# A change to a kernel

A Trainium2 kernel in raw Bass. Each change is traced through the code before it is run; then its result is given, and at the end why.

## The inputs

From the reference program:

~~~python
D_MODEL = 1024
BATCH = 1
SEQ = 256
DEPTH = 1
D_MIX = D_MODEL
GLA_HEADS = 4
GLA_HEAD_V = (D_MIX // 2) // GLA_HEADS
GLA_HEAD_K = GLA_HEAD_V // 2
GLA_GATE_RANK = 16
GLA_GATE_TAU = 16.0
GLA_CHUNK = 64
MOBA_HEADS = 4
MOBA_HEAD_DIM = (D_MIX - GLA_HEADS * GLA_HEAD_V) // MOBA_HEADS
MOBA_BLOCK = 256
MOBA_TOPK = 3
MOBA_QUERY_GROUP = 8
ROPE_THETA = 10000.0
D_FF = -(-8 * D_MODEL // (3 * 256)) * 256
EPS = 1e-6
GLA_QK = GLA_HEADS * GLA_HEAD_K
GLA_V = GLA_HEADS * GLA_HEAD_V
MOBA_W = MOBA_HEADS * MOBA_HEAD_DIM
IN_SIZES = (GLA_QK, GLA_QK, GLA_V, GLA_V, GLA_GATE_RANK, MOBA_W, MOBA_W, MOBA_W)
IN_OFFSETS = tuple(int(o) for o in np.cumsum((0,) + IN_SIZES))
D_IN_PROJ = IN_OFFSETS[-1]
kernel_name = "hymba_gla_moba_hybrid_block"
_drawn_inputs = setup_inputs
def setup_inputs(seed: int = 0) -> dict:
    key = jax.random.key(seed)
    ks = jax.random.split(key, 16)
    f32 = jnp.float32
    nrm = lambda k, shape, fan: jax.random.normal(k, shape, f32) * (fan ** -0.5)
    gain = lambda k, shape: 1.0 + 0.02 * jax.random.normal(k, shape, f32)
    x = jax.random.normal(ks[0], (BATCH, SEQ, D_MODEL), f32)
    offsets = jax.random.randint(ks[1], (BATCH, 1), 0, 1024, dtype=jnp.int32)
    positions = (offsets + jnp.arange(SEQ, dtype=jnp.int32)[None, :]).astype(jnp.int32)
    return {
        "x": x,
        "positions": positions,
        "norm1_gain": gain(ks[2], (DEPTH, D_MODEL)),
        "w_in": nrm(ks[3], (DEPTH, D_MODEL, D_IN_PROJ), D_MODEL),
        "w_gate_up": nrm(ks[4], (DEPTH, GLA_GATE_RANK, GLA_QK), GLA_GATE_RANK),
        "b_gate": 0.1 * jax.random.normal(ks[5], (DEPTH, GLA_QK), f32),
        "gla_out_gain": gain(ks[6], (DEPTH, GLA_HEAD_V)),
        "moba_out_gain": gain(ks[7], (DEPTH, MOBA_HEAD_DIM)),
        "w_out": nrm(ks[8], (DEPTH, D_MIX, D_MODEL), D_MIX),
        "norm2_gain": gain(ks[9], (DEPTH, D_MODEL)),
        "w_ffn_gate": nrm(ks[10], (DEPTH, D_MODEL, D_FF), D_MODEL),
        "w_ffn_up": nrm(ks[11], (DEPTH, D_MODEL, D_FF), D_MODEL),
        "w_ffn_down": nrm(ks[12], (DEPTH, D_FF, D_MODEL), D_FF),
        "final_norm_gain": gain(ks[13], (D_MODEL,)),
    }
def setup_inputs(seed=0):
    import zlib
    import numpy as np
    out = dict(_drawn_inputs(seed))
    spreads = {}
    factors = {'b_gate': 3.565,
     'gla_out_gain': 7.518,
     'moba_out_gain': 4.533,
     'norm2_gain': 4.757,
     'final_norm_gain': 2.75}
    for name, (base, spread) in spreads.items():
        noise = np.random.default_rng([zlib.crc32(name.encode()), seed]).standard_normal(out[name].shape)
        drawn = base * np.exp(spread * noise) if base else spread * noise
        out[name] = __import__('jax').numpy.asarray(drawn.astype(out[name].dtype))
    for name, factor in factors.items():
        out[name] = (out[name] * factor).astype(out[name].dtype)
    return out
~~~

## The kernel

This version passes the check below. Parts that the changes do not touch are left out, as marked.

~~~python
from contextlib import ExitStack
import numpy as np
import concourse.bass as bass
from concourse import mybir
P = 128
SEQ, D = 256, 1024
T = SEQ // P
KC = D // P
HEADS = 4
DV = 128
DK = 64
PAIRS = HEADS // 2
MID = P // 2
RANK = 16
TAU = 16.0
QK = HEADS * DK
W = HEADS * DV
HALF = DV // 2
# ... lines 19 to 21 left out
GQK, GV, GR, LOW, MQ, MK, MV = np.cumsum([0, 2 * QK, W, W, RANK, W, W]).tolist()
# ... lines 23 to 32 left out
LOW_COPIES = [P, KC, P // (2 * RANK), RANK]
SCALE = float(DV) ** -0.5
# ... lines 35 to 42 left out
NORM1_ROW, NORM2_ROW, GLA_ROW, MOBA_ROW, GAIN_ROWS = 0, KC, 2 * KC, 2 * KC + 1, 2 * KC + 2
TWO_PI_BITS, TWO_PI_SCALE = 0x6487ED5110B4611A62633145C, 96
def two_pi_parts(n):
    rest, parts = TWO_PI_BITS, []
    for _ in range(n):
        grain = 1 << max(rest.bit_length() - 12, 0)
        part = rest // grain * grain
        parts.append(float(part) / 2.0 ** TWO_PI_SCALE)
        rest -= part
    return parts
def phase_unit(j):
    return PHASE0 + 3 * j - (1 if j else 0)
def fill(u):
    return u // RAW + (1 if u % RAW >= EARLY else 0)
def build_block(nc, x, positions, norm1_gain, w_in, w_gate_up, b_gate, gla_out_gain, moba_out_gain,
                w_out, norm2_gain, w_ffn_gate, w_ffn_up, w_ffn_down, final_norm_gain, inv_freq, out):
# ... lines 59 to 62 left out
    with ExitStack() as ctx:
        def sb(name, shape, dt=f32):
            return ctx.enter_context(nc.sbuf_tensor(name, [P, *shape], dt))
        def sem(name):
            return ctx.enter_context(nc.semaphore(name))
        acc = ctx.enter_context(nc.psum_tensor("acc", [P, 4, 512], f32))
        aux = ctx.enter_context(nc.psum_tensor("aux", [P, 4, 512], f32))
        raw = sb("raw", [RAW, UNIT])
        w_hi = sb("w_hi", [RING, UNIT], f32r)
        w_lo = sb("w_lo", [RING, UNIT], f32r)
        x_sb = sb("x_sb", [T, D])
        aT_hi = sb("aT_hi", [KC, SEQ], f32r)
        aT_lo = sb("aT_lo", [KC, SEQ], f32r)
# ... lines 76 to 84 stand in the diff
        one = sb("one", [1])
        minus_half = sb("minus_half", [2 * HEADS])
        gains = sb("gains", [GAIN_ROWS])
# ... lines 88 to 94 stand in the diff
        ss_f = sb("ss_f", [len(X3_PARTS)])
        ms_f = sb("ms_f", [len(X3_PARTS)])
        ms = sb("ms", [3, T])
        rstd = sb("rstd", [3, T])
        ss_h = sb("ss_h", [2, 2 * HEADS])
# ... lines 100 to 102 left out
        lowT = sb("lowT", [SEQ])
        qdT = sb("qdT", [PAIRS, 2, SEQ])
        kiT = sb("kiT", [PAIRS, SEQ])
        qcT = sb("qcT", [PAIRS, P])
        state = sb("state", [HEADS, DV])
# ... lines 108 to 110 left out
        gv = sb("gv", [T, W])
        mv = sb("mv", [T, W])
        reuse_a = sb("reuse_a", [1024])
        reuse_b = sb("reuse_b", [1024])
        reuse_c = sb("reuse_c", [1536])
        reuse_d = sb("reuse_d", [1024])
        reuse_e = sb("reuse_e", [2048])
        reuse_f = sb("reuse_f", [2048])
        gate_bias = mv[:, 0, W - QK:W]
        rot_tmp = mv[:, :, 0:HEADS * HALF].rearrange("p t (h d) -> p t h d", h=HEADS)
        low_w = w_hi[:, RING - 1, 0:KC * P].rearrange("p (k r w n) -> p k r w n", k=KC, w=2, n=RANK)
# ... lines 122 to 127 stand in the diff
        gain_f = reuse_a[:, :]
        gqk = reuse_a[:, :].rearrange("p (t n) -> p t n", t=T)
# ... lines 130 to 135 stand in the diff
        squares = reuse_c[:, 0:1024]
        silu_g = reuse_c[:, 0:512].rearrange("p (t n) -> p t n", t=T)
        hidden = reuse_c[:, 512:1024].rearrange("p (t n) -> p t n", t=T)
        out_sb = reuse_e[:, :].rearrange("p (t n) -> p t n", t=T)
        m_raw = reuse_d[:, :].rearrange("p (t h d) -> p t h d", t=T, h=HEADS)
        o_moba = m_raw
        m_flat = reuse_d[:, :].rearrange("p (t n) -> p t n", t=T)
        m_rot = reuse_e[:, :].rearrange("p (w t h d) -> p w t h d", w=2, t=T, h=HEADS)
        s_0 = reuse_e[:, 0:512].rearrange("p (h k) -> p h k", h=HEADS)
        s_1 = reuse_e[:, 512:1536].rearrange("p (h k) -> p h k", h=HEADS)
        mT = reuse_f[:, :].rearrange("p (w h s) -> p w h s", w=2, h=HEADS)
# ... lines 147 to 153 stand in the diff
        bias_loaded = sem("bias_loaded")
        first_loaded = [sem(f"first_loaded_{n}") for n in range(4 * EARLY)]
        warm_built = sem("warm_built")
        row0_hi_ready = sem("row0_hi_ready")
        up_zeroed = sem("up_zeroed")
        up_loaded = sem("up_loaded")
        pos_loaded = sem("pos_loaded")
        freq_loaded = sem("freq_loaded")
# ... lines 162 to 167 stand in the diff
        consts_built = sem("consts_built")
        ident_built = sem("ident_built")
        pool_seq = sem("pool_seq")
        act_seq = sem("act_seq")
        dve_seq = sem("dve_seq")
        gains_in_psum = sem("gains_in_psum")
        gains_ready = sem("gains_ready")
# ... lines 175 to 181 left out
        low_in_psum = sem("low_in_psum")
# ... lines 183 to 198 left out
        log_a_ready = sem("log_a_ready")
# ... lines 200 to 246 left out
        out1_left_ready = sem("out1_left_ready")
        out1_right_ready = sem("out1_right_ready")
        block = ctx.enter_context(nc.Block())
        @block.sync
        def _(sp):
# ... lines 252 to 263 stand in the diff
                    sp.dma_start(dst, src).then_inc(raw_loaded[slot], 16)
            def rows_unit(slot, w, row, n_rows, col, width):
                buf = raw[:, slot, :].rearrange("p (k n) -> p k n", k=n_rows)
                half = n_rows // 2
                load_unit(slot, [(buf[:, h * half:(h + 1) * half, :],
                                  w[row + h * half * P:row + (h + 1) * half * P, col:col + width]
                                  .rearrange("(k p) n -> p k n", p=P)) for h in range(2)])
            def gate_up_unit(slot, j, h):
                buf = raw[:, slot, :].rearrange("p (k w n) -> p k w n", k=4, w=2)
                rows = slice(4 * P * h, 4 * P * (h + 1))
                load_unit(slot, [(buf[:, :, g, :], w[0, rows, bass.ds(j * FF, FF)].rearrange("(k p) n -> p k n", p=P))
                                 for g, w in enumerate((w_ffn_gate, w_ffn_up))])
            def down_unit(slot, j):
                buf = raw[:, slot, :].rearrange("p (k n) -> p k n", k=2)
                load_unit(slot, [(buf[:, k, :], w_ffn_down[0, bass.ds(j * FF + k * P, P), :]) for k in range(2)])
            def raw_free(u):
                if isinstance(u, int) and u < RAW + EARLY:
                    sp.wait_ge(first_lo_ready, 4 * (u - RAW + 1))
# ... lines 282 to 288 stand in the diff
                                     (GLA_ROW, 1, gla_out_gain), (MOBA_ROW, 1, moba_out_gain)):
                sp.dma_start(other_rows[row - KC:row - KC + n_rows, :], src).then_inc(rows_loaded, 16)
            sp.wait_ge(up_zeroed, 1)
            for n in range(2):
                sp.dma_start(w_up[n * RANK:(n + 1) * RANK, :], w_gate_up[0]).then_inc(up_loaded, 16)
            sp.dma_start(gate_bias, b_gate.to_broadcast([P, QK])).then_inc(bias_loaded, 16)
# ... lines 295 to 310 left out
            sp.wait_ge(x2_ready, 2 * T)
            sp.dma_start(gain_f, final_norm_gain.unsqueeze(0).to_broadcast([P, D])).then_inc(gain_f_loaded, 16)
            with sp.Fori(0, LOOPED) as i:
# ... lines 314 to 318 left out
            for ready, t, cols in ((out0_left_ready, 0, slice(0, 512)), (out0_right_ready, 0, slice(512, D)),
                                   (out1_left_ready, 1, slice(0, SHARE))):
                sp.wait_ge(ready, 1)
                sp.dma_start(out[0, t * P:(t + 1) * P, cols], out_sb[:, t, cols]).then_inc(out_stored, 16)
            sp.wait_ge(out_stored, 16 * 2 * T)
        @block.gpsimd
        def _(pool):
            n_seq = [0]
            def then(ins):
                n_seq[0] += 1
                ins.then_inc(pool_seq, 1)
                pool.wait_ge(pool_seq, n_seq[0])
            then(nc.gpsimd.memset(ident[:, :], 0.0))
            nc.gpsimd.affine_select(out=ident[:, :], in_=ident[:, :], compare_op=ALU.not_equal, fill=1.0, base=0,
                                    pattern=[[-1, P]], channel_multiplier=1).then_inc(ident_built, 1)
            nc.gpsimd.memset(w_up[:, :], 0.0).then_inc(up_zeroed, 1)
            nc.gpsimd.memset(half_pi[:, :], float(np.pi / 2))
# ... lines 336 to 359 stand in the diff
                pool.wait_ge(ss_ready, norm * T + t + 1)
                then(nc.gpsimd.tensor_scalar(ms[:, norm, t:t + 1], ss[:, norm, t:t + 1], 1.0 / D, EPS, ALU.mult, ALU.add))
                nc.gpsimd.tensor_tensor(rstd[:, norm, t:t + 1], ms[:, norm, t:t + 1], minus_half[:, 0:1],
                                        ALU.pow).then_inc(rstd_ready, 1)
            pool.wait_ge(low_hi_ready, 1)
            nc.gpsimd.tensor_tensor(low_w[:, :, :, 1, :], low_raw[:, :, :].unsqueeze(2).to_broadcast(LOW_COPIES),
                                    low_w[:, :, :, 0, :].bitcast(f32), ALU.subtract).then_inc(low_lo_ready, 1)
# ... lines 367 to 369 left out
            nc.gpsimd.memset(reuse_b[:, :], 0.0).then_inc(a_zeroed, 1)
# ... lines 371 to 376 left out
            for n, (t, lo, hi) in enumerate(X3_PARTS):
                pool.wait_ge(x3_sums_ready, n + 1)
                then(nc.gpsimd.tensor_scalar(ms_f[:, n:n + 1], ss_f[:, n:n + 1], 1.0 / D,
# ... lines 380 to 384 left out
        def _(pe):
            def product(dst, k, t, right_hi, right_lo, first, last, left_hi=aT_hi, left_lo=aT_lo):
                tok = slice(t * P, (t + 1) * P)
                nc.tensor.matmul(dst, left_hi[:, k, tok], right_hi, start=first, stop=False)
                nc.tensor.matmul(dst, left_hi[:, k, tok], right_lo, start=False, stop=False)
                return nc.tensor.matmul(dst, left_lo[:, k, tok], right_hi, start=False, stop=last)
# ... lines 391 to 396 left out
            def warm_up(n):
                for _ in range(n):
                    nc.tensor.matmul(acc[:, 2, 0:SEQ], warm[:, 0:P], warm, start=True, stop=True)
            pe.wait_ge(warm_built, 1)
            warm_up(6)
            pe.wait_ge(ident_built, 1)
# ... lines 403 to 411 stand in the diff
                        last = nc.tensor.transpose(aux[:, bank, (k % 2) * SEQ + t * P:(k % 2) * SEQ + (t + 1) * P],
# ... lines 413 to 426 stand in the diff
                pe.wait_ge(xT_hi_ready, k + 1)
                pe.wait_ge(first_hi_ready, k) if k else pe.wait_ge(row0_hi_ready, 1)
                for t in range(T):
                    nc.tensor.matmul(acc[:, t, :], aT_hi[:, k, toks[t]], right_hi, start=k == 0, stop=False)
                pe.wait_ge(first_lo_ready, k + 1)
                for t in range(T):
                    nc.tensor.matmul(acc[:, t, :], aT_hi[:, k, toks[t]], right_lo, start=False, stop=False)
                pe.wait_ge(xT_lo_ready, k + 1)
                for t in range(T):
                    last = nc.tensor.matmul(acc[:, t, :], aT_lo[:, k, toks[t]], right_hi, start=False, stop=k == KC - 1)
                    if k == KC - 1 and t == 0:
# ... lines 438 to 440 left out
            def other_gains():
                pe.wait_ge(gains_ready, 1)
                pe.wait_ge(rows_loaded, 48)
                nc.tensor.transpose(aux[:, 3, 0:GAIN_ROWS - KC], other_rows[0:GAIN_ROWS - KC, :],
                                    ident[0:GAIN_ROWS - KC, 0:GAIN_ROWS - KC]).then_inc(gains_in_psum, 1)
            def gate_low():
                pe.wait_ge(low_hi_ready, 1)
                pe.wait_ge(low_lo_ready, 1)
                pe.wait_ge(xT_hi_ready, KC)
                pe.wait_ge(xT_lo_ready, KC)
                for k in range(KC):
                    left = w_hi[:, RING - 1, k * P:(k + 1) * P]
                    nc.tensor.matmul(aux[:, 2, 0:SEQ], left, aT_hi[:, k, :], start=k == 0, stop=False)
                    last = nc.tensor.matmul(aux[:, 2, 0:SEQ], left, aT_lo[:, k, :], start=False, stop=k == KC - 1)
                last.then_inc(low_in_psum, 1)
            def in_unit(u, midway=()):
# ... lines 457 to 460 left out
                for t in range(T):
                    for k in range(4):
                        last = product(acc[:, 2 * (b % 2) + t, :], 4 * h + k, t, *weights(u % RING, 512, k),
# ... lines 464 to 470 left out
            def transposes(bank, blocks):
                for n, src in enumerate(blocks):
                    last = nc.tensor.transpose(aux[:, bank, n * P:(n + 1) * P], src, ident[:, :])
                return last
            def logits():
                pe.wait_ge(lowT_ready, 1)
                pe.wait_ge(up_loaded, 32)
                for t in range(T):
                    last = nc.tensor.matmul(aux[:, 1, t * QK:(t + 1) * QK], lowT[:, t * P:(t + 1) * P], w_up[:, :], start=True, stop=True)
                last.then_inc(logits_in_psum, 1)
# ... lines 481 to 490 stand in the diff
                for bank, src in ((1, q_mid), (2, k_mid)):
                    transposes(bank, [src[:, t, pair * P:(pair + 1) * P] for pair in range(PAIRS)
                                      for t in range(T)]).then_inc(glaT_in_psum, 1)
                transposes(0, [q_cum[:, pair * P:(pair + 1) * P] for pair in range(PAIRS)]).then_inc(glaT_in_psum, 1)
            def moba_transposed(which):
# ... lines 496 to 504 left out
            def gla_scores():
                pe.wait_ge(glaT_by_act, 2)
                pe.wait_ge(glaT_by_dve, 1)
                for t in range(T):
                    tok = slice(t * P, (t + 1) * P)
                    for pair in range(PAIRS):
                        col = (t * PAIRS + pair) * P
                        for par in range(2):
                            rows = slice(par * DK, (par + 1) * DK)
                            last = nc.tensor.matmul(aux[:, 1 + par, col:col + P], kiT[rows, pair, tok],
                                                    qdT[rows, pair, par, tok], start=True, stop=True)
                last.then_inc(a_in_psum, 1)
            def moba_scores():
# ... lines 518 to 524 left out
                for h in range(HEADS):
                    last = nc.tensor.matmul(aux[:, 2 + h // 2, (h % 2) * SEQ:(h % 2 + 1) * SEQ], mT[:, 0, h, P:SEQ],
# ... lines 527 to 533 left out
            def moba_outputs():
# ... lines 535 to 537 left out
                for t, bank in ((0, 3), (1, 0)):
                    for h in range(HEADS):
                        for k in range(t + 1):
                            last = nc.tensor.matmul(aux[:, bank, h * DV:(h + 1) * DV], probT[:, t + k, h, :],
                                                    mv[:, k, h * DV:(h + 1) * DV], start=k == 0, stop=k == t)
                    last.then_inc(moba_in_psum, 1)
            def gla_updates():
# ... lines 545 to 553 stand in the diff
                pe.wait_ge(states_ready, 2)
                for t in range(T):
                    for h in range(HEADS):
                        cols = slice(h * DV, (h + 1) * DV)
                        last = nc.tensor.matmul(aux[:, 1 + t, cols], a_gla[:, t, h, :], gv[:, t, cols],
                                                start=True, stop=t == 0)
                        if t:
                            last = nc.tensor.matmul(aux[:, 1 + t, cols], qcT[:, h // 2, :], state[:, h, :],
# ... lines 562 to 569 left out
            def out_product(t, group, n):
                for k in range(4):
                    u = IN_UNITS + 2 * group + k // 2
                    last = product(acc[:, 2 * t + n, :], group * HEADS + k, t,
# ... lines 574 to 579 left out
            def x2_transposed(part):
                t, n = part // 2, part % 2
                pe.wait_ge(x2_ready, part + 1)
                transposes(X2T_BANKS[part], [x_sb[:, t, k * P:(k + 1) * P]
# ... lines 584 to 601 left out
            def down_part(slot, t, lo_col, hi_col, first=False, last=False, ks=(0, 1), stop=False):
                left = (aT_hi, aT_lo) if last else (pT_hi, pT_lo)
                n = lo_col // 512
                for k in ks:
                    ins = product(acc[:, 2 * t + n, lo_col - 512 * n:hi_col - 512 * n], k, t,
# ... lines 607 to 632 left out
            for k in range(KC):
# ... lines 634 to 658 left out
            for t in range(T):
                pe.wait_ge(x2T_hi_ready, (t + 1) * KC)
                pe.wait_ge(x2T_lo_ready, (t + 1) * KC)
# ... lines 662 to 688 left out
        @block.scalar
        def _(act):
            n_seq = [0]
            def then(ins):
                n_seq[0] += 1
# ... lines 694 to 699 stand in the diff
                act.wait_ge(raw_loaded[slot % RAW], fills * 32)
                if used is not None:
                    act.wait_ge(unit_used, used)
                nc.scalar.copy(w_hi[:, slot % RING, :], raw[:, slot % RAW, :]).then_inc(hi_ready, 1)
            def split(u):
                split_as(u, fill(u), u - RING + 1 if u >= RING else None)
            def sum_squares(norm, t):
                nc.scalar.activation(reuse_f[:, t * D:(t + 1) * D], x_sb[:, t, :], ACT.Square,
                                     accum_out=ss[:, norm, t:t + 1]).then_inc(ss_ready, 1)
            def take_block(b, dst):
                for t in range(T):
# ... lines 711 to 715 left out
                    nc.scalar.activation(dst[:, t], acc[:, 2 * (b % 2) + t, :], ACT.Copy,
                                         scale=rstd[:, 0, t:t + 1]).then_inc(block_ready, 1)
            def take_xT(chunks):
                for k in chunks:
                    act.wait_ge(xT_in_psum, k // 2 + 1)
                    nc.scalar.mul(aT_hi[:, k, :], aux[:, k // 2, (k % 2) * SEQ:(k % 2 + 1) * SEQ],
                                  gains[:, NORM1_ROW + k:NORM1_ROW + k + 1]).then_inc(xT_hi_ready, 1)
            def split_first(n):
                act.wait_ge(first_loaded[n], 16)
                cols = slice((n % 4) * 512, (n % 4 + 1) * 512)
                nc.scalar.copy(w_hi[:, n // 4, cols], raw[:, n // 4, cols]).then_inc(first_hi_ready, 1)
            act.wait_ge(gains_ready, 1)
            take_xT((0, 1))
            for n in range(1, KC):
                split_first(n)
                if n % 2:
                    take_xT((n + 1, n + 2) if n < KC - 1 else ())
            act.wait_ge(low_loaded, 16)
            nc.scalar.copy(low_w[:, :, :, 0, :], low_raw[:, :, :].unsqueeze(2).to_broadcast(LOW_COPIES)).then_inc(low_hi_ready, 1)
            split(2)
            for t in range(T):
                sum_squares(0, t)
# ... lines 738 to 743 stand in the diff
            nc.scalar.activation(soft, soft, ACT.Ln, bias=one[:, :]).then_inc(soft_ready, 1)
            act.wait_ge(angles_ready, 1)
            act.wait_ge(consts_built, 1)
            nc.scalar.activation(sin_t[:, :, :], ang.rearrange("p (t d) -> p t d", t=T), ACT.Sin)
# ... lines 748 to 755 stand in the diff
            nc.scalar.activation(reuse_c[:, 1024:1536], aux[:, 3, :], ACT.Exp).then_inc(cum_exp_ready, 1)
            split(6)
            split(7)
            take_block(1, m_flat)
            split(8)
            act.wait_ge(glaT_in_psum, 1)
            nc.scalar.copy(qdT[0:DK, :, 0, :], aux[0:DK, 1, :].rearrange("p (a s) -> p a s", a=PAIRS)).then_inc(glaT_by_act, 1)
# ... lines 763 to 791 left out
            take_block(4, gv)
# ... lines 793 to 797 left out
            def take_headsT(group, banks):
                row = (MOBA_ROW, GLA_ROW)[group]
                base = group * HEADS
                for t, bank in enumerate(banks):
                    act.wait_ge(headsT_in_psum, 2 * group + t + 1)
                    nc.scalar.mul(aT_hi[:, base:base + HEADS, t * P:(t + 1) * P],
                                  aux[:, bank, :].rearrange("p (h q) -> p h q", h=HEADS),
                                  gains[:, row:row + 1]).then_inc(headsT_hi_ready, 1)
            def take_r(t):
                nc.scalar.activation(silu_r[:, t, :, :], acc[:, 2 + t, :].rearrange("p (h v) -> p h v", h=HEADS), ACT.Silu,
# ... lines 808 to 819 left out
            def take_x2T(t):
                for k in range(KC):
# ... lines 822 to 842 left out
            def take_hiddenT(dst):
                nc.scalar.copy(dst, aux[:, 1, :].rearrange("p (k s) -> p k s", k=2)).then_inc(hiddenT_hi_ready, 1)
            def ffn_phase(j, u, fills, slot, parity, n_units=3):
                act.wait_ge(hiddenT_in_psum, j)
                act.wait_ge(unit_used, u)
                take_hiddenT(pT_hi[:, :, :])
# ... lines 849 to 851 left out
            ffn_phase(1, phase_unit(1), fill(phase_unit(2) + 1), phase_unit(1), 1)
            with act.Fori(0, LOOPED) as i:
                for a in range(2):
                    ffn_phase(i * 2 + (2 + a), i * 6 + phase_unit(2 + a), i * 2 + fill(phase_unit(3 + a) + 1),
                              phase_unit(2 + a), a)
            ffn_phase(PHASES - 1, phase_unit(PHASES - 1), fill(phase_unit(PHASES) + 1), phase_unit(PHASES - 1),
# ... lines 858 to 860 left out
            def x3_squares(n):
                t, lo, hi = X3_PARTS[n]
                act.wait_ge(x3_ready, n + 1)
                nc.scalar.activation(reuse_f[:, t * D + lo:t * D + hi], x_sb[:, t, lo:hi], ACT.Square,
# ... lines 865 to 878 left out
            act.dma_start(out[0, P:SEQ, SHARE:D], out_sb[:, 1, SHARE:D]).then_inc(out_stored, 16)
        @block.vector
        def _(dve):
            n_seq = [0]
            def then(ins):
                n_seq[0] += 1
                ins.then_inc(dve_seq, 1)
                dve.wait_ge(dve_seq, n_seq[0])
            def split(u, slot=None):
                slot = u if slot is None else slot
                dve.wait_ge(hi_ready, u - EARLY + 1)
                nc.vector.tensor_tensor(w_lo[:, slot % RING, :], raw[:, slot % RAW, :],
                                        w_hi[:, slot % RING, :].bitcast(f32), ALU.subtract).then_inc(lo_ready, 1)
            def lo_of_scaled(out_lo, src, gain, hi):
                return nc.vector.scalar_tensor_tensor(out=out_lo, in0=src, scalar=gain, in1=hi.bitcast(f32),
                                                      op0=ALU.mult, op1=ALU.subtract)
            def take_xT(chunks):
                for k in chunks:
                    dve.wait_ge(xT_hi_ready, k // 2 * 2 + 2)
                    lo_of_scaled(aT_lo[:, k, :], aux[:, k // 2, (k % 2) * SEQ:(k % 2 + 1) * SEQ],
                                 gains[:, NORM1_ROW + k:NORM1_ROW + k + 1], aT_hi[:, k, :]).then_inc(xT_lo_ready, 1)
            def split_first(n):
                slot, cols = n // 4, slice((n % 4) * 512, (n % 4 + 1) * 512)
                if n:
                    dve.wait_ge(first_hi_ready, n)
                else:
                    dve.wait_ge(first_loaded[0], 16)
                    nc.vector.tensor_copy(w_hi[:, 0, cols], raw[:, 0, cols]).then_inc(row0_hi_ready, 1)
                    dve.wait_ge(row0_hi_ready, 1)
                nc.vector.tensor_tensor(w_lo[:, slot, cols], raw[:, slot, cols], w_hi[:, slot, cols].bitcast(f32),
                                        ALU.subtract).then_inc(first_lo_ready, 1)
            nc.vector.memset(warm.bitcast(f32), 0.0).then_inc(warm_built, 1)
            dve.wait_ge(gains_in_psum, 1)
            nc.vector.tensor_copy(gains[:, 0:KC], acc[:, 3, 0:KC]).then_inc(gains_ready, 1)
# ... lines 913 to 918 stand in the diff
            take_xT((0,))
            for n in range(1, KC):
                take_xT((n,))
                split_first(n)
            def nearest_turns():
                then(nc.vector.tensor_scalar(turns, ang, 1.0 / (2.0 * np.pi), MAGIC, ALU.mult, ALU.add))
# ... lines 925 to 931 stand in the diff
            then(last)
# ... lines 933 to 949 stand in the diff
            dve.wait_ge(bias_loaded, 16)
            for t in range(T):
                last = nc.vector.scalar_tensor_tensor(out=log_a[:, t, :], in0=aux[:, 1, t * QK:(t + 1) * QK],
                                                      scalar=rstd[:, 0, t:t + 1], in1=gate_bias, op0=ALU.mult, op1=ALU.add)
            last.then_inc(logits_ready, 1)
            nearest_turns()
            for part in two_pi_parts(3):
                take_off(turns, part)
            then(nc.vector.tensor_scalar(ang, ang, PI_BELOW, -PI_BELOW, ALU.min, ALU.max))
# ... lines 959 to 966 stand in the diff
                dve.wait_ge(sin_ready, 1)
                cos, sin = (v[:, :, :].unsqueeze(2).to_broadcast([P, T, HEADS, HALF]) for v in (cos_t, sin_t))
                a, b = m_raw[:, :, :, 0:HALF], m_raw[:, :, :, HALF:DV]
                out_a, out_b = m_rot[:, which, :, :, 0:HALF], m_rot[:, which, :, :, HALF:DV]
                nc.vector.tensor_tensor(out_a, a, cos, ALU.mult)
                nc.vector.tensor_tensor(out_b, b, cos, ALU.mult)
                then(nc.vector.tensor_tensor(rot_tmp, b, sin, ALU.mult))
                then(nc.vector.tensor_tensor(out_a, out_a, rot_tmp, ALU.subtract))
                then(nc.vector.tensor_tensor(rot_tmp, a, sin, ALU.mult))
# ... lines 976 to 978 left out
            nc.vector.scalar_tensor_tensor(out=q_mid, in0=gqk[:, :, 0:QK], scalar=float(DK) ** -0.5, in1=q_mid,
                                           op0=ALU.mult, op1=ALU.mult).then_inc(gla_ops_ready, 1)
            nc.vector.tensor_tensor(k_mid, gqk[:, :, QK:2 * QK], k_mid, ALU.mult).then_inc(gla_ops_ready, 1)
            nc.vector.scalar_tensor_tensor(out=q_cum, in0=gqk[:, 1, 0:QK], scalar=float(DK) ** -0.5, in1=q_cum,
                                           op0=ALU.mult, op1=ALU.mult).then_inc(gla_ops_ready, 1)
            nc.vector.tensor_tensor(k_end, gqk[:, 0, QK:2 * QK], k_end, ALU.mult).then_inc(gla_ops_ready, 1)
# ... lines 985 to 989 left out
            nc.vector.tensor_copy(qdT[DK:P, :, 1, :], aux[DK:P, 1, :].rearrange("p (a s) -> p a s", a=PAIRS)).then_inc(glaT_by_dve, 1)
# ... lines 991 to 996 left out
            mask = gla_mask[:, :].bitcast(i32).unsqueeze(1).to_broadcast([P, PAIRS, P])
            for t, bank in ((0, 1), (1, 2)):
                dve.wait_ge(a_in_psum, 1)
                for par in range(2):
                    last = nc.vector.copy_predicated(a_gla[:, t, par:HEADS:2, :], mask,
                                                     aux[:, 1 + par, t * PAIRS * P:(t + 1) * PAIRS * P]
# ... lines 1003 to 1008 left out
            then(nc.vector.tensor_tensor(s_0, aux[:, 1, :].rearrange("p (h k) -> p h k", h=HEADS),
                                         causal[:, P:2 * P].unsqueeze(1).to_broadcast([P, HEADS, P]), ALU.add))
            then(nc.vector.reduce_max(row_max[:, 0:HEADS], s_0, AX.X))
            nc.vector.tensor_scalar(neg_max[:, 0:HEADS], row_max[:, 0:HEADS], -SCALE, None, ALU.mult).then_inc(max_ready, 1)
            for n in range(2):
                dve.wait_ge(scores_in_psum, n + 2)
                last = nc.vector.tensor_tensor(s_1[:, 2 * n:2 * n + 2, :], aux[:, 2 + n, :].rearrange("p (h k) -> p h k", h=2),
                                               causal[:, :].unsqueeze(1).to_broadcast([P, 2, 2 * P]), ALU.add)
            then(last)
            then(nc.vector.reduce_max(row_max[:, HEADS:2 * HEADS], s_1, AX.X))
# ... lines 1019 to 1026 left out
            def head_squares(group):
                dve.wait_ge(sq_ready, 2 * group + 2)
                then(nc.vector.reduce_sum(ss_h[:, group, :], squares.rearrange("p (c v) -> p c v", v=DV), AX.X))
            def normed(group, t, bank, dst):
                factor = rstd_h[:, group, t * HEADS:(t + 1) * HEADS].unsqueeze(2).to_broadcast([P, HEADS, DV])
                return nc.vector.tensor_tensor(dst, aux[:, bank, :].rearrange("p (h v) -> p h v", h=HEADS), factor, ALU.mult)
            dve.wait_ge(probs_ready, 2)
            then(nc.vector.scalar_tensor_tensor(out=l2_h[:, :], in0=row_sum[:, :], scalar=EPS, in1=row_sum[:, :],
                                                op0=ALU.mult, op1=ALU.mult))
            head_squares(0)
            nc.vector.scalar_tensor_tensor(out=ms_h[:, 0, :], in0=ss_h[:, 0, :], scalar=1.0 / DV, in1=l2_h[:, :],
                                           op0=ALU.mult, op1=ALU.add).then_inc(ms_h_ready, 1)
            dve.wait_ge(update_in_psum, 1)
            for par in range(2):
                rows = slice(par * DK, (par + 1) * DK)
                own = (aux[rows, 1, :], state[rows, :, :].rearrange("p h v -> p (h v)"))
                src, dst = (v.rearrange("p (a e v) -> p a e v", a=PAIRS, e=2)[:, :, par, :] for v in own)
                nc.vector.tensor_copy(dst, src).then_inc(states_ready, 1)
# ... lines 1045 to 1049 left out
            def take_headsT(group, banks):
                row = (MOBA_ROW, GLA_ROW)[group]
                base = group * HEADS
                for t, bank in enumerate(banks):
                    dve.wait_ge(headsT_hi_ready, 2 * group + t + 1)
                    dst = slice(base, base + HEADS), slice(t * P, (t + 1) * P)
                    lo_of_scaled(aT_lo[:, dst[0], dst[1]], aux[:, bank, :].rearrange("p (h q) -> p h q", h=HEADS),
                                 gains[:, row:row + 1], aT_hi[:, dst[0], dst[1]]).then_inc(headsT_lo_ready, 1)
            take_headsT(0, (3, 0))
            head_squares(1)
            nc.vector.tensor_scalar(ms_h[:, 1, :], ss_h[:, 1, :], 1.0 / DV, EPS, ALU.mult, ALU.add).then_inc(ms_h_ready, 1)
# ... lines 1061 to 1063 left out
            then(normed(1, 1, 2, o_gla[:, 1, :, :]))
# ... lines 1065 to 1068 left out
            def residual(t, n, ready):
                cols = slice(512 * n, 512 * n + 512)
                nc.vector.tensor_tensor(x_sb[:, t, cols], acc[:, 2 * t + n, :], x_sb[:, t, cols], ALU.add).then_inc(ready, 1)
            def take_x2T(t):
                for k in range(KC):
                    dve.wait_ge(x2T_hi_ready, t * KC + k // 4 * 4 + 4)
                    tok = slice(t * P, (t + 1) * P)
# ... lines 1076 to 1095 left out
            def take_hiddenT(j, hi, lo):
                dve.wait_ge(hiddenT_hi_ready, j)
                nc.vector.tensor_tensor(lo, aux[:, 1, :].rearrange("p (k s) -> p k s", k=2), hi.bitcast(f32),
                                        ALU.subtract).then_inc(hiddenT_lo_ready, 1)
            def ffn_phase(j, u, slot, parity, n_units=3):
                take_hiddenT(j, pT_hi[:, :, :], pT_lo[:, :, :])
# ... lines 1102 to 1111 left out
            def x3_part(n):
# ... lines 1113 to 1116 left out
                else:
                    dve.wait_ge(partial_added, 1)
                    nc.vector.tensor_tensor(x_sb[:, t, lo:hi], aux[:, LAST_BANKS[n - 3], 0:hi - lo], x_sb[:, t, lo:hi],
                                            ALU.add).then_inc(x3_ready, 1)
            def gain_part(n):
                t, lo, hi = X3_PARTS[n]
                dve.wait_ge(x3_ready, n + 1)
                nc.vector.tensor_tensor(out_sb[:, t, lo:hi], x_sb[:, t, lo:hi], gain_f[:, lo:hi], ALU.mult).then_inc(gained, 1)
# ... lines 1125 to 1140 left out
def kernel(**inputs):
# ... lines 1142 to 1147 left out
    arrays["inv_freq"] = _np.power(_np.float32(ROPE_THETA), -_np.arange(HALF, dtype=_np.float32) / HALF)[None].astype(_np.float32)
    args = [nc.dram_tensor(f"in_{name}", a.shape, _mybir.dt.from_np(a.dtype), kind="ExternalInput").ap()
            for name, a in arrays.items()]
    out = nc.dram_tensor("out", (1, SEQ, D), _mybir.dt.float32, kind="ExternalOutput").ap()
# ... lines 1152 to 1154 left out
~~~

## The check

Each version is built for the chip and then run in the instruction-level simulator with its race detector on. The run must end, and the outputs must be finite and agree with the reference within bounds. A version can fail by a data race, a semaphore race, a deadlock, NaN or inf, wrong values, a read of memory that it has not written, or a refusal by the build. The simulator fills memory that was never written with NaN and refuses most reads of bytes that still belong to an earlier tile. The race detector takes semaphore waits and drains, with what follows from them, as order. Queue order serves between TensorE's matmuls and transposes, except in the row-tile case below; on another engine it does not order a compute instruction's write after an earlier compute instruction's read, whatever the distance. It also counts as data races, when nothing orders them, two engines on one PSUM bank and 32-partition quadrant, reads included; two matmuls from different row tiles of one tiling mode into one bank and quadrant; and two Pool instructions in which different Q7 cores both read or both write the same 16 partitions, the cores being counted from each operand's start partition. A wait on an engine's compute instruction covers its earlier compute instructions. Most reads of SBUF or PSUM bytes last written under another tensor's name are refused, padding included.

## Change 1, to the kernel above

~~~diff
--- before.py
+++ after.py
@@ -76,9 +76,9 @@
         pT_hi = sb("pT_hi", [2, SEQ], f32r)
         pT_lo = sb("pT_lo", [2, SEQ], f32r)
         ident = sb("ident", [P])
-        tri_mid = sb("tri_mid", [P])
-        tri_cum = sb("tri_cum", [P])
-        tri_rest = sb("tri_rest", [P])
+        tri_mid = sb("tri_mid", [P], f32r)
+        tri_cum = sb("tri_cum", [P], f32r)
+        tri_rest = sb("tri_rest", [P], f32r)
         gla_mask = sb("gla_mask", [P])
         causal = sb("causal", [2 * P])
         half_pi = sb("half_pi", [1])
@@ -88,7 +88,6 @@
         low_raw = sb("low_raw", [KC, RANK])
         w_up = sb("w_up", [QK])
         pos_f = sb("pos_f", [T])
-        freq = sb("freq", [HALF])
         cos_t = sb("cos_t", [T, HALF])
         sin_t = sb("sin_t", [T, HALF])
         ss = sb("ss", [2, T])
@@ -122,6 +121,9 @@
         turns_hi = w_lo[:, RING - 2, 0:P]
         pos_i = reuse_c[0:T, 0:P].bitcast(i32)
         pos_rows = reuse_c[0:T, P:2 * P]
+        freq_row = reuse_c[0:1, 2 * P:2 * P + HALF]
+        freq_col = reuse_c[0:HALF, 3 * P:3 * P + 1]
+        freq = acc[:, 3, P:P + HALF]
         warm = w_lo[:, RING - 1, 0:SEQ]
         gain_rows = reuse_d[:, 0:P]
         other_rows = reuse_d[:, P:2 * P]
@@ -130,6 +132,8 @@
         o_gla = reuse_a[:, :].rearrange("p (t h v) -> p t h v", t=T, h=HEADS)
         soft = reuse_b[:, 0:512].rearrange("p (t n) -> p t n", t=T)
         log_a = reuse_b[:, 512:1024].rearrange("p (t n) -> p t n", t=T)
+        log_hi = pT_hi[:, :, :].rearrange("p k s -> p (k s)")
+        log_lo = pT_lo[:, :, :].rearrange("p k s -> p (k s)")
         a_gla = reuse_b[:, :].rearrange("p (t h s) -> p t h s", t=T, h=HEADS)
         q_mid, k_mid = (reuse_c[:, 512 * i:512 * i + 512].rearrange("p (t n) -> p t n", t=T) for i in range(2))
         k_end, q_cum = (reuse_c[:, 1024 + QK * i:1024 + QK * (i + 1)] for i in range(2))
@@ -147,7 +151,7 @@
         probT = reuse_f[:, 0:1536].rearrange("p (b h q) -> p b h q", b=3, h=HEADS)
         silu_r = reuse_f[:, 0:1024].rearrange("p (t h v) -> p t h v", t=T, h=HEADS)
         ang, turns, turns_lo, sin_arg = (reuse_e[:, n * T * HALF:(n + 1) * T * HALF] for n in range(4))
-        x_loaded = [sem(f"x_loaded_{part}") for part in ("tile0", "tile1_left", "tile1_right")]
+        x_loaded = [sem(f"x_loaded_{part}") for part in ("tile0_left", "tile0_right", "tile1_left", "tile1_right")]
         rows_loaded = sem("rows_loaded")
         norm1_loaded = sem("norm1_loaded")
         low_loaded = sem("low_loaded")
@@ -162,6 +166,8 @@
         pos_cast = sem("pos_cast")
         pos_in_psum = sem("pos_in_psum")
         pos_ready = sem("pos_ready")
+        freq_in_psum = sem("freq_in_psum")
+        freq_ready = sem("freq_ready")
         gain_f_loaded = sem("gain_f_loaded")
         raw_loaded = [sem(f"raw_loaded_{s}") for s in range(RAW)]
         out_stored = sem("out_stored")
@@ -252,12 +258,10 @@
             def load_first(n):
                 sp.dma_start(raw[:, n // 4, (n % 4) * 512:(n % 4 + 1) * 512],
                              w_in[0, n * P:(n + 1) * P, BLOCKS[0]:BLOCKS[0] + 512]).then_inc(first_loaded[n], 16)
-            sp.dma_start(x_sb[:, 0, :], x[0, 0:P, :]).then_inc(x_loaded[0], 16)
-            load_first(0)
-            for half in range(2):
-                cols = slice(512 * half, 512 * half + 512)
-                sp.dma_start(x_sb[:, 1, cols], x[0, P:SEQ, cols]).then_inc(x_loaded[1 + half], 16)
-            for n in range(1, KC):
+            for n in range(2 * T):
+                t, cols = n // 2, slice(n % 2 * 512, n % 2 * 512 + 512)
+                sp.dma_start(x_sb[:, t, cols], x[0, t * P:(t + 1) * P, cols]).then_inc(x_loaded[n], 16)
+            for n in range(KC):
                 load_first(n)
             def load_unit(slot, parts):
                 for dst, src in parts:
@@ -282,7 +286,6 @@
                 else:
                     sp.wait_ge(lo_ready, u - RAW - EARLY + 1)
             sp.dma_start(low_raw[:, :, :], w_in[0, :, LOW:LOW + RANK].rearrange("(k p) n -> p k n", p=P)).then_inc(low_loaded, 16)
-            sp.dma_start(freq[:, :], inv_freq.to_broadcast([P, HALF])).then_inc(freq_loaded, 16)
             for u in range(EARLY, RAW):
                 rows_unit(u, w_in[0], (u % 2) * 4 * P, 4, BLOCKS[u // 2], 512)
             for row, n_rows, src in ((NORM2_ROW, KC, norm2_gain.rearrange("l (k p) -> (l k) p", p=P)),
@@ -336,24 +339,25 @@
             nc.gpsimd.memset(one[:, :], 1.0)
             nc.gpsimd.memset(qdT[:, :, :, :], 0.0)
             nc.gpsimd.memset(state[:, :, :], 0.0)
-            nc.gpsimd.memset(tri_mid[:, :], 1.0 / TAU)
-            nc.gpsimd.memset(tri_cum[:, :], 1.0 / TAU)
-            nc.gpsimd.memset(tri_rest[:, :], 1.0 / TAU)
+            mid, cum, rest = (tri[:, :].bitcast(f32) for tri in (tri_mid, tri_cum, tri_rest))
+            nc.gpsimd.memset(mid, 1.0 / TAU)
+            nc.gpsimd.memset(cum, 1.0 / TAU)
+            nc.gpsimd.memset(rest, 1.0 / TAU)
             nc.gpsimd.memset(gla_mask[:, :], 1.0)
             nc.gpsimd.memset(causal[:, :], 0.0)
             then(nc.gpsimd.memset(minus_half[:, :], -0.5))
-            for tri in (tri_mid[:, :], tri_cum[:, :], gla_mask[:, :]):
-                nc.gpsimd.affine_select(out=tri, in_=tri, compare_op=ALU.is_ge, fill=0.0, base=0,
+            for dst, tri in ((tri_mid[:, :], mid), (tri_cum[:, :], cum), (gla_mask[:, :], gla_mask[:, :])):
+                nc.gpsimd.affine_select(out=dst, in_=tri, compare_op=ALU.is_ge, fill=0.0, base=0,
                                         pattern=[[1, P]], channel_multiplier=-1)
-            nc.gpsimd.affine_select(out=tri_rest[:, :], in_=tri_rest[:, :], compare_op=ALU.is_ge, fill=0.0, base=-1,
+            nc.gpsimd.affine_select(out=tri_rest[:, :], in_=rest, compare_op=ALU.is_ge, fill=0.0, base=-1,
                                     pattern=[[-1, P]], channel_multiplier=1)
             diagonal = causal[:, P:2 * P]
             then(nc.gpsimd.affine_select(out=diagonal, in_=diagonal, compare_op=ALU.is_ge, fill=MASKED, base=0,
                                          pattern=[[-1, P]], channel_multiplier=1))
-            nc.gpsimd.memset(tri_mid[0:MID, MID:P], 0.0)
-            before_mid = tri_mid[0:MID, 0:MID]
+            nc.gpsimd.memset(tri_mid[0:MID, MID:P].bitcast(f32), 0.0)
+            before_mid = tri_mid[0:MID, 0:MID].bitcast(f32)
             then(nc.gpsimd.memset(before_mid, -1.0 / TAU))
-            nc.gpsimd.affine_select(out=before_mid, in_=before_mid, compare_op=ALU.is_ge, fill=0.0, base=-1,
+            nc.gpsimd.affine_select(out=tri_mid[0:MID, 0:MID], in_=before_mid, compare_op=ALU.is_ge, fill=0.0, base=-1,
                                     pattern=[[-1, MID]], channel_multiplier=1).then_inc(consts_built, 1)
             pool.wait_ge(consts_built, 1)
             def wide_rstd(norm, t):
@@ -403,9 +407,7 @@
             pe.wait_ge(norm1_loaded, 16)
             nc.tensor.transpose(acc[:, 3, NORM1_ROW:NORM1_ROW + KC], gain_rows[0:KC, :],
                                 ident[0:KC, 0:KC]).then_inc(gains_in_psum, 1)
-            warm_up(5)
-            pe.wait_ge(pos_cast, 1)
-            nc.tensor.transpose(acc[:, 3, KC:KC + T], pos_rows, ident[0:T, 0:T]).then_inc(pos_in_psum, 1)
+            warm_up(4)
             def x_transposed(t, banks):
                 for bank in banks:
                     for k in (2 * bank, 2 * bank + 1):
@@ -413,14 +415,21 @@
                                                    x_sb[:, t, k * P:(k + 1) * P], ident[:, :])
                     if t == T - 1:
                         last.then_inc(xT_in_psum, 1)
-            pe.wait_ge(x_loaded[0], 16)
-            x_transposed(0, (0, 1))
-            warm_up(2)
-            pe.wait_ge(x_loaded[1], 16)
-            x_transposed(1, (0, 1))
-            x_transposed(0, (2, 3))
-            pe.wait_ge(x_loaded[2], 16)
-            x_transposed(1, (2, 3))
+            for n in range(2 * T):
+                pe.wait_ge(x_loaded[n], 16)
+                x_transposed(n // 2, (2 * (n % 2), 2 * (n % 2) + 1))
+                if n == 0:
+                    warm_up(1)
+                    pe.wait_ge(freq_loaded, 16)
+                    nc.tensor.transpose(acc[0:HALF, 3, KC + T:KC + T + 1], freq_row, ident[0:1, 0:1]).then_inc(freq_in_psum, 1)
+                if n == 1:
+                    warm_up(1)
+                    pe.wait_ge(pos_cast, 1)
+                    nc.tensor.transpose(acc[:, 3, KC:KC + T], pos_rows, ident[0:T, 0:T]).then_inc(pos_in_psum, 1)
+                if n == 2:
+                    warm_up(1)
+                    pe.wait_ge(freq_ready, 1)
+                    nc.tensor.transpose(freq, freq_col.to_broadcast([HALF, P]), ident[0:HALF, 0:HALF]).then_inc(freq_in_psum, 1)
             def first_row(k):
                 right_hi, right_lo = weights(k // 4, 512, k % 4)
                 toks = [slice(t * P, (t + 1) * P) for t in range(T)]
@@ -481,10 +490,12 @@
             def cumulate():
                 pe.wait_ge(log_a_ready, 1)
                 pe.wait_ge(consts_built, 1)
-                for t in range(T):
-                    nc.tensor.matmul(aux[:, 2, t * QK:(t + 1) * QK], tri_mid[:, :], log_a[:, t, :], start=True, stop=True)
+                nc.tensor.matmul(aux[:, 2, :], tri_mid[:, :], log_hi, start=True, stop=False)
+                nc.tensor.matmul(aux[:, 2, :], tri_mid[:, :], log_lo, start=False, stop=True)
                 for t, tri in enumerate((tri_rest, tri_cum)):
-                    last = nc.tensor.matmul(aux[:, 3, t * QK:(t + 1) * QK], tri[:, :], log_a[:, t, :], start=True, stop=True)
+                    cols = slice(t * QK, (t + 1) * QK)
+                    nc.tensor.matmul(aux[:, 3, cols], tri[:, :], log_hi[:, cols], start=True, stop=False)
+                    last = nc.tensor.matmul(aux[:, 3, cols], tri[:, :], log_lo[:, cols], start=False, stop=True)
                 last.then_inc(cum_in_psum, 1)
             def gla_transposed():
                 pe.wait_ge(gla_ops_ready, 3)
@@ -545,9 +556,11 @@
                 pe.wait_ge(block_ready, 10)
                 pe.wait_ge(gla_ops_ready, 4)
                 for pair in range(PAIRS):
-                    cols = slice(pair * 2 * DV, (pair + 1) * 2 * DV)
-                    last = nc.tensor.matmul(aux[:, 1, cols], k_end[:, pair * P:(pair + 1) * P], gv[:, 0, cols],
-                                            start=True, stop=True)
+                    for par in range(2):
+                        h, rows = 2 * pair + par, slice(par * DK, (par + 1) * DK)
+                        cols = slice(h * DV, (h + 1) * DV)
+                        last = nc.tensor.matmul(aux[rows, 1, cols], k_end[:, h * DK:(h + 1) * DK], gv[:, 0, cols],
+                                                start=True, stop=True)
                 last.then_inc(update_in_psum, 1)
             def gla_outputs():
                 pe.wait_ge(a_ready, 2)
@@ -694,6 +707,7 @@
                 ins.then_inc(act_seq, 1)
                 act.wait_ge(act_seq, n_seq[0])
             act.dma_start(gain_rows[0:KC, :], norm1_gain.rearrange("l (k p) -> (l k) p", p=P)).then_inc(norm1_loaded, 16)
+            act.dma_start(freq_row, inv_freq).then_inc(freq_loaded, 16)
             act.dma_start(pos_i, positions.rearrange("b (t p) -> (b t) p", p=P)).then_inc(pos_loaded, 16)
             nc.scalar.preload_act_table(ACT.Exp)
             def split_as(slot, fills, used=None):
@@ -738,6 +752,8 @@
             split(3)
             take_block(0, gqk)
             split(4)
+            act.wait_ge(low_in_psum, 1)
+            split(5)
             act.wait_ge(logits_ready, 1)
             then(nc.scalar.activation(soft, log_a, ACT.Abs))
             then(nc.scalar.activation(soft, soft, ACT.Exp, scale=-1.0))
@@ -748,8 +764,6 @@
             nc.scalar.activation(cos_t[:, :, :], sin_arg.rearrange("p (t d) -> p t d", t=T), ACT.Sin,
                                  bias=half_pi[:, :], scale=-1.0).then_inc(sin_ready, 1)
             nc.scalar.preload_act_table(ACT.Exp)
-            act.wait_ge(low_in_psum, 1)
-            split(5)
             act.wait_ge(cum_in_psum, 1)
             nc.scalar.activation(reuse_c[:, 0:512], aux[:, 2, :], ACT.Exp)
             nc.scalar.activation(reuse_c[:, 512:1024], aux[:, 2, :], ACT.Exp, scale=-1.0)
@@ -913,6 +927,8 @@
             dve.wait_ge(gains_ready, 1)
             dve.wait_ge(pos_loaded, 16)
             nc.vector.tensor_copy(pos_rows, pos_i).then_inc(pos_cast, 1)
+            dve.wait_ge(freq_in_psum, 1)
+            nc.vector.tensor_copy(freq_col, acc[0:HALF, 3, KC + T:KC + T + 1]).then_inc(freq_ready, 1)
             dve.wait_ge(pos_in_psum, 1)
             nc.vector.tensor_copy(pos_f[:, :], acc[:, 3, KC:KC + T]).then_inc(pos_ready, 1)
             split_first(0)
@@ -925,7 +941,7 @@
                 then(nc.vector.tensor_scalar(turns, turns, -MAGIC, None, ALU.add))
             def take_off(n, part):
                 then(nc.vector.scalar_tensor_tensor(out=ang, in0=n, scalar=-part, in1=ang, op0=ALU.mult, op1=ALU.add))
-            dve.wait_ge(freq_loaded, 16)
+            dve.wait_ge(freq_in_psum, 2)
             dve.wait_ge(pos_ready, 1)
             for t in range(T):
                 last = nc.vector.tensor_scalar(ang[:, t * HALF:(t + 1) * HALF], freq[:, :], pos_f[:, t:t + 1], None, ALU.mult)
@@ -933,17 +949,17 @@
             nearest_turns()
             then(nc.vector.tensor_copy(turns_hi, turns))
             then(nc.vector.tensor_tensor(turns_lo, turns, turns_hi.bitcast(f32), ALU.subtract))
-            for part in two_pi_parts(5)[:2]:
-                take_off(turns_hi.bitcast(f32), part)
-                take_off(turns_lo, part)
             split(2)
-            for part in two_pi_parts(5)[2:]:
+            for part in two_pi_parts(5)[:3]:
                 take_off(turns_hi.bitcast(f32), part)
                 take_off(turns_lo, part)
             dve.wait_ge(low_in_psum, 1)
             nc.vector.tensor_copy(lowT[:, :], aux[:, 2, 0:SEQ]).then_inc(lowT_ready, 1)
             dve.wait_ge(gains_in_psum, 2)
             nc.vector.tensor_copy(gains[:, KC:GAIN_ROWS], aux[:, 3, 0:GAIN_ROWS - KC]).then_inc(gains_ready, 1)
+            for part in two_pi_parts(5)[3:]:
+                take_off(turns_hi.bitcast(f32), part)
+                take_off(turns_lo, part)
             split(3)
             dve.wait_ge(logits_in_psum, 1)
             dve.wait_ge(rstd_ready, T)
@@ -959,8 +975,9 @@
             nc.vector.scalar_tensor_tensor(out=sin_arg, in0=ang, scalar=-1.0, in1=ang, op0=ALU.mult, op1=ALU.max).then_inc(angles_ready, 1)
             split(4)
             dve.wait_ge(soft_ready, 1)
-            nc.vector.scalar_tensor_tensor(out=log_a, in0=log_a, scalar=0.0, in1=soft, op0=ALU.min,
-                                           op1=ALU.subtract).then_inc(log_a_ready, 1)
+            then(nc.vector.scalar_tensor_tensor(out=log_a, in0=log_a, scalar=0.0, in1=soft, op0=ALU.min, op1=ALU.subtract))
+            then(nc.vector.tensor_copy(log_hi, reuse_b[:, 512:1024]))
+            nc.vector.tensor_tensor(log_lo, reuse_b[:, 512:1024], log_hi.bitcast(f32), ALU.subtract).then_inc(log_a_ready, 1)
             split(5)
             def rotate(which):
                 dve.wait_ge(block_ready, 4 + 2 * which)
~~~

### Trace

1. The hunks, in order.
   - tri_mid, tri_cum and tri_rest become f32r.
   - The SBUF `freq` goes. `freq_row` and `freq_col` are views of reuse_c, and `freq` is now acc bank 3, columns 128 to 191.
   - `log_hi`/`log_lo` are views of pT_hi/pT_lo.
   - x_loaded has four semaphores; freq_in_psum and freq_ready are new.
   - SP loads x in four halves and drops the freq broadcast.
   - Pool builds the triangles through f32 bitcasts.
   - PE places the gains, freq and pos transposes around four groups of x transposes, with fewer warm-ups.
   - cumulate uses hi/lo products in aux banks 2 and 3.
   - gla_updates writes 64-row outputs in aux bank 1.
   - ACT loads freq_row, and split(5) with its low_in_psum wait moves up.
   - DVE copies freq_col, reorders the reductions of ang, and splits log_a.

2. Triangles. Does every byte of tri_mid get a value before PE reads it? `memset(mid, 1.0 / TAU)` fills it, affine_select writes the f32r tensor, the two corner pieces are rewritten, and the last select increments consts_built, for which PE waits. The three selects before `then(...causal...)` are covered by that wait on Pool, since a wait on a later compute instruction covers its earlier compute instructions. The values are 0 and ±1/16, exact in any rounding. This closes.

3. x loads. For n = 0..3, SP writes x_sb[:, n//2, half n%2] on x_loaded[n], and PE transposes chunks 0 to 3 or 4 to 7 of tile n//2 into aux banks 0,1 or 2,3. `last.then_inc(xT_in_psum, 1)` fires for t = 1 at each bank, so n=2 gives counts 1 and 2, n=3 gives 3 and 4, and `xT_in_psum, k // 2 + 1` is met with both tiles done. Each bank takes tile 0 first and then tile 1 on the same engine. This closes.

4. The freq data path. ACT loads freq_row, one row of 64 floats in reuse_c columns 256 to 319, on freq_loaded. PE transposes it into acc[0:64, 3, 10:11] (KC+T = 10), freq_in_psum 1. DVE copies it to freq_col, freq_ready 1. PE transposes the broadcast [64,128] into acc[:, 3, 128:192], freq_in_psum 2. DVE waits for 2 and reads freq. All bytes are written before they are read, shapes agree, and both increments come from PE in order, so the wait at 2 means both. Pos views sit at columns 0 to 255 of reuse_c, so there is no overlap.

5. Who else is in acc bank 3 meanwhile? PE's instructions there are gains (columns 0 to 7), freq column (10), pos (8, 9), freq (128 to 191). DVE's reads there are gains, freq column, pos_f, then freq. The Trainium skill's PSUM page says two engines on one bank and 32-partition quadrant collide even at disjoint columns, so each neighbouring pair needs a wait.

6. Gains read against the freq column write. DVE: `dve.wait_ge(gains_in_psum, 1)` then `tensor_copy(gains[:, 0:KC], acc[:, 3, 0:KC]).then_inc(gains_ready, 1)`. PE after the gains transpose: warm_up(4) into acc bank 2, `pe.wait_ge(x_loaded[0], 16)`, four x transposes into aux, warm_up(1), `pe.wait_ge(freq_loaded, 16)`, then the transpose into acc[0:HALF, 3, 10:11]. x_loaded[0] and freq_loaded come from DMAs that wait on nothing from DVE. Does any wait imply gains_ready? None of these does. The removed version reached its second write of the bank only after `pe.wait_ge(pos_cast, 1)`, and pos_cast follows `dve.wait_ge(gains_ready, 1)`; that protection is gone for this write. PE writing quadrants 0 and 1 of bank 3 and DVE reading the same quadrants are unordered.

7. Freq column read against the pos write. DVE increments pos_cast, then waits freq_in_psum 1 and reads acc[0:HALF, 3, 10:11], freq_ready 1. PE at n=1 waits x_loaded[1] and pos_cast 1 only, then writes acc[:, 3, 8:10] over all four quadrants. pos_cast is incremented before the freq_col copy, so it says nothing of that copy. freq_ready is awaited only at n=2. Unordered again, in quadrants 0 and 1.

8. pos_f read against the freq write. At n=2 PE waits x_loaded[2] and freq_ready 1, then writes acc[:, 3, 128:192]. DVE's pos_f copy comes after the freq_col copy, so freq_ready does not cover it, and PE never waits for pos_ready. A third unordered pair, in all quadrants.

9. Is the ang read of freq safe against block 1, which reuses acc bank 3? The ang multiplies end in `then(last)`, and split(2) with its lo_ready increment comes later on DVE. Block 1's weights come from units after those, though the wait in in_unit is left out. Nothing printed opposes it.

10. cumulate. log_hi is copied from log_a and log_lo is the remainder, each behind a `then`. Columns t*256 match `tri_rest` on t=0 and `tri_cum` on t=1. In bank 3 the second group's start clears bits of the whole bank, but the first group has already finished both products, so its sum survives. Bank 2 has one group of 512 columns. pT is used next in the FFN phases, far later.

11. gla_updates. h = 2*pair + par writes rows 64*par, columns 128*h, exactly the blocks that `rearrange("p (a e v) ...")[:, :, par, :]` copies to state. An output starting at partition 64 is a legal column tile, and both use all 128 contraction rows.

12. ACT and DVE moves. split(5) now precedes logits_ready; its low_in_psum wait still precedes the overwrite of the low_w slot RING-1. gate_low depends on low_hi and low_lo, not on logits, so no cycle appears. DVE's turns_hi in w_lo slot RING-2 is last used before the second nearest_turns, ahead of split(4). This closes.

13. Forecast. The build should go through and the arithmetic should hold, but steps 6, 7 and 8 leave PE writes and DVE reads in acc bank 3 with no wait between them. The absence of order holds on every schedule, and step 6's pair comes first in program order. A data race on a PSUM bank is expected.

Verdict before the run: it fails with a data race (chance of passing: 4 in 100).

### Result

The version failed with a data race.

~~~text
PsumBankConflict: PSUM bank conflict (core 0): PE WRITE(acc) and the earlier DVE READ(acc) both use PSUM bank 3, partitions 0-31, and nothing orders them: the earlier instruction is DVE instruction #2 and engine PE is only synchronized with DVE instructions through #1.
Prior Instruction I-1821 : DVE TensorCopy wait:S[gains_in_psum]>=1 out=[dt.float32@gains_set:[[18, 128], [1, 8]]] in=[dt.float32@acc_set+1536:[[2048, 128], [1, 8]]]  update:S[gains_ready]++1
Current Instruction I-330 :  PE Matmult wait:S[freq_loaded]>=16 out=[dt.float32@acc_set+1546:[[2048, 64], [1, 1]]] in=[dt.float32@ident_set:[[128, 1], [1, 1]], dt.float32@reuse_c_set+256:[[1536, 1], [1, 64]]] start_tensor_calc=True stop_tensor_calc=True is_transpose=True tile_size=(32, 64) tile_position=(0, 0)  update:S[freq_in_psum]++1
~~~

## Trying a fix

Step 6 of the trace found this fault: I-330 is the frequency-column transpose, writing acc bank 3 behind `freq_loaded` only, and I-1821 is the DVE gains copy that increments `gains_ready`. PE must wait for that copy. Steps 7 and 8 name the same slip at the next two transposes, which need `freq_ready` and `pos_ready`.

~~~diff
--- before.py
+++ after.py
@@ -422,12 +422,15 @@
                     warm_up(1)
                     pe.wait_ge(freq_loaded, 16)
+                    pe.wait_ge(gains_ready, 1)
                     nc.tensor.transpose(acc[0:HALF, 3, KC + T:KC + T + 1], freq_row, ident[0:1, 0:1]).then_inc(freq_in_psum, 1)
                 if n == 1:
                     warm_up(1)
                     pe.wait_ge(pos_cast, 1)
+                    pe.wait_ge(freq_ready, 1)
                     nc.tensor.transpose(acc[:, 3, KC:KC + T], pos_rows, ident[0:T, 0:T]).then_inc(pos_in_psum, 1)
                 if n == 2:
                     warm_up(1)
                     pe.wait_ge(freq_ready, 1)
+                    pe.wait_ge(pos_ready, 1)
                     nc.tensor.transpose(freq, freq_col.to_broadcast([HALF, P]), ident[0:HALF, 0:HALF]).then_inc(freq_in_psum, 1)
             def first_row(k):
~~~

PE and DVE now alternate on acc bank 3: each of the three writes waits for the DVE read before it. No cycle appears, because DVE's copies need only PE transposes already issued, and every awaited count is reached. The remaining risk is a fault that this one hid, in the f32r cumulate, the 64-row updates or block 1's reuse of bank 3 behind a left-out wait. Step 9's argument likely covers the last. Chance of passing: 85 in 100.

The patched version passed the check.

The run confirms, in the simulator, that with the three waits no race and no other failure is left; the patched version was not run on a chip. It cures the fault. PE gives up its writes beside DVE's reads of bank 3, and since its queue is in order, the x transposes behind each wait stand behind it too. At n=2 `pe.wait_ge(freq_ready, 1)` is now redundant. The forecast's "need only PE transposes already issued" is false: `dve.wait_ge(pos_loaded, 16)`, a DMA wait, precedes two copies. No run tested the second and third waits alone.

## Why change 1 failed

The Trainium skill's PSUM page gives the rule: two engines on one bank and 32-partition quadrant conflict even at disjoint columns. Before the change, PE's next bank-3 write stood behind `pe.wait_ge(pos_cast, 1)`, and DVE increments pos_cast only after `dve.wait_ge(gains_ready, 1)`. On a chip an overlap would raise `PSUM_COLLISION` and could corrupt the read, by the same page; whether the two overlap in time there was not run.

The trace in hindsight. The forecast was right, and step 6 decided it. Two details are false, and neither bears on the verdict. Step 1 says fewer warm-ups, but the diff keeps the number: `warm_up(5)` and `warm_up(2)` became `warm_up(4)` and three `warm_up(1)`, seven both times. Step 2 counts three selects before the causal one, where four stand with the one for tri_rest. Steps 7 and 8 named two further unordered pairs; the patched version has neither, since it adds waits on freq_ready and pos_ready, though no run reported them singly. The passing run settles, for the simulator only, the doubts over the triangles, cumulate, gla_updates and the moved split(5). Step 9 rested on the left-out wait in in_unit, and step 12 on the value of RING, which is not printed.

To carry over. When a change adds an access to a PSUM bank that another engine also uses, or moves one ahead of a wait, check each pair that shares a 32-partition quadrant, even at disjoint columns. Some wait, direct or through other waits, must order the two. Here that means that PE's write comes behind a semaphore raised by or after DVE's read.
